# A change to a kernel

A Trainium2 kernel in raw Bass. Each change is traced through the code before it is run; then its result is given, and at the end why.

## The inputs

From the reference program:

~~~python
D_MODEL = 1024
BATCH = 1
SEQ = 512
DEPTH = 1
DEC_BATCH = 8
DEC_SEQ = 1
PAST_LEN = 2048
PAGE_SIZE = 128
F32 = jnp.float32
EPS = 1e-6
N_META = 16
N_BRANCH = 4
BRANCH_W = D_MODEL // N_BRANCH
HA = 4
DVA = BRANCH_W // HA
DQA = DVA // 2
QBLK = 128
HB = 4
DKB = BRANCH_W // HB
DVB = BRANCH_W // HB
RET_CHUNK = 128
ROPE_BASE = 10000.0
WC = BRANCH_W
HC = 4
BWC = WC // HC
CONV_W = 4
LRU_C = 8.0
HD = 4
DVD = BRANCH_W // HD
DKD = DVD // 2
GLA_RANK = 16
GLA_TAU = 16.0
GLA_CHUNK = 16
N_GROUPS = 4
EXP_PER_GROUP = 4
N_EXPERTS = N_GROUPS * EXP_PER_GROUP
TOP_K_IN = 2
D_EXPERT = 256
SPLITS = (HA * 2 * DQA, HA * 2 * DQA, HA * DVA,
          HB * DKB, HB * DKB, HB * DVB, HB * DVB,
          WC, WC,
          HD * DKD, HD * DKD, HD * DVD, HD * DVD, GLA_RANK)
IN_W = sum(SPLITS)
kernel_name = 'hybrid_diffattn_retention_rglru_gla_hmoe_step'
~~~

## The kernel

This version passes the check below. Parts that the changes do not touch are left out, as marked.

~~~python
from contextlib import ExitStack
import concourse.bass as bass
from concourse import mybir
F32 = mybir.dt.float32
I32 = mybir.dt.int32
ALU = mybir.AluOpType
ACT = mybir.ActivationFunctionType
X = mybir.AxisListType.X
P = 128
DM = 1024
KT = DM // P
META, SEQ, DEC = 16, 512, 8
L = META + SEQ
T = L + DEC
HT = T // 2
N = SEQ + DEC
HN = N // 2
NB = 5
TAIL = L - 4 * P
H = 4
PAST, PAGE = 2048, 128
PAGES = PAST // PAGE
HALF = PAGES // 2
SLOTS = PAGES + 1
XT = L + 2 * DEC
NV = 2
# ... lines 27 to 32 stand in the diff
EPS = 1e-6
LAM0 = 0.8 - 0.6
NEG = -1.0e30
C_ID, C_PERM, C_B32, C_B64, C_ONE = 0, 128, 256, 384, 512
# ... lines 37 to 40 left out
C_MASK = C_DT + H * L
C_DEC = C_MASK + 144
# ... lines 43 to 49 stand in the diff
V_WA = V_ST + 64
V_WX = V_WA + 256
# ... lines 52 to 55 left out
PROJ = (["AQ0", "AQ1", "AK0", "AK1", "V0", "V1", "V2", "V3", "AMS0", "AMS1", "AMS2", "AMS3",
# ... lines 57 to 67 left out
N_IN = len(CHUNKS)
MERGES = [f"G{n}{m}" for n in "BC" for m in range(KT)] + [f"GD{m}" for m in range(KT)] + [f"GA{m}" for m in range(KT)]
# ... lines 70 to 76 stand in the diff
        def sem(name):
            return ctx.enter_context(nc.semaphore(name))
        def scratch(name, shape):
            return nc.dram_tensor(name, shape, F32, kind="Internal").ap()
# ... lines 81 to 87 stand in the diff
        ring = sb("ring", RING * WCH)
        sgd = sb("sgd", KT * N)
        qk = sb("qk", 8 * T)
        bg, cg, dr = sb("bg", 2 * T), sb("cg", 2 * T), sb("dr", 2 * T)
        cx = sb("cx", 2 * (L + 3))
        dqk = sb("dqk", 2 * XT)
        dv = sb("dv", 2 * XT)
        ea = sb("ea", NV * XT)
        vtok = sb("vtok", NB * 512)
        br = sb("br", 8 * N)
        kv = sb("kv", SLOTS * 256)
        tmp = sb("tmp", 4288)
        qb = sb("qb", 2144)
        sgt = sb("sgt", 2 * N)
# ... lines 102 to 107 stand in the diff
        def vv(at, n=1, rows=slice(0, P)):
            return vec[rows, at:at + n]
        def view(t, off, *dims):
            n = 1
            for d in dims:
                n *= d
            a = t[:, off:off + n]
            if len(dims) == 1:
                return a
            names = "abcd"[:len(dims)]
            return a.rearrange(f"p ({' '.join(names)}) -> p {' '.join(names)}", **dict(zip(names[1:], dims[1:])))
        ident = cc(C_ID, P)
        xnv, xraw = view(xn, 0, KT, T), view(tmp, 0, KT, T)
        tT = view(xn, 0, KT, N)
        aqk, bqk = view(qk, 0, 4, T), view(qk, 4 * T, 4, T)
        acc = view(qk, 0, KT, N)
# ... lines 124 to 134 left out
        asq, arr = view(tmp, 0, 4, T), view(tmp, 4 * T, 4, T)
# ... lines 136 to 150 left out
        sc = small[:, 136:200]
# ... lines 152 to 157 left out
        qk8 = sgt[0:DEC, 0:512]
        vb = view(tmp, 0, 2, NV, XT)
# ... lines 160 to 178 stand in the diff
        t8, t8_ev, s_qk, s_v = sem("t8"), sem("t8_ev"), sem("s_qk"), sem("s_v")
        sco, smx, sexp, scomb = sem("sco"), sem("smx"), sem("sexp"), sem("scomb")
        swt, swt_ev, sav, sav_ev = sem("swt"), sem("swt_ev"), sem("sav"), sem("sav_ev")
        rot_ok, conv_ok = sem("rot_ok"), sem("conv_ok")
        at_s, at_w, at_o, ob_ev = sem("at_s"), sem("at_w"), sem("at_o"), sem("ob_ev")
# ... lines 184 to 209 stand in the diff
            def __call__(self, ins):
                self.n += 1
                ins.then_inc(self.s, 1)
# ... lines 213 to 215 left out
        def fold(a, w):
            return a.rearrange("p (a b) -> p a b", a=2)
        POOL_OUTS = 4
        @block.sync
        def _(sp):
            def reader_done(c):
                name = CH[c]
                if name in MERGES and name[1] != "D":
                    sp.wait_ge(pj, AT["P" + name[1:]] + 1)
# ... lines 225 to 231 stand in the diff
                name = CH[c]
                if c >= RING:
                    reader_done(c - RING)
                if name in CHUNKS:
                    src, n = w_in[c], 1024
                elif name in MERGES:
                    src, n = w_mg[c - N_IN], 1280
                elif name.startswith("DP"):
                    src, n = w_dp[int(name[2])], 1024
                else:
                    src, n = w_out[int(name[2])], 1024
# ... lines 243 to 319 left out
            while c < len(CH):
# ... lines 321 to 355 stand in the diff
                pe.wait_ge(w_ld[c % RING], 16 * (c // RING + 1))
            def wsl(c, k, n=P):
                s = c % RING * WCH
                return ring[:, s + k * P:s + k * P + n]
            def free(t):
                if t >= 2:
                    pe.wait_ge(pj_free, t - 1)
# ... lines 363 to 603 left out
            for m in range(KT):
# ... lines 605 to 607 left out
                if m == 0:
                    pe.wait_ge(br_ok, 3)
# ... lines 610 to 613 left out
            stat("DOS", cc(C_B32, P), [osq[:, t, :] for t in range(2)], HN)
            pe.wait_ge(br_ok, 4)
# ... lines 616 to 681 stand in the diff
            act.dma_start(cst[:, :], const_d).then_inc(ld_c, 16)
            act.dma_start(vec[:, :], vec_d).then_inc(ld_v, 16)
            act.wait_ge(ld_x, 16)
            for k in range(KT):
                if k >= 2:
                    act.wait_ge(xms, k - 1)
                act.activation(view(kv, (k % 2) * T, T), xraw[:, k, :], ACT.Square).then_inc(x_sq, 1)
            act.wait_ge(ld_c, 16)
            act.wait_ge(ld_v, 16)
            eps = cc(C_EPS)
# ... lines 692 to 867 left out
            for g in range(2):
                act.activation(osq[:, g, :], brv[:, 6 + g, :], ACT.Square).then_inc(d_sq, 1)
            copy("DOS", osd[:, 0, :], HN, ACT.Sqrt, bias=eps, scale=0.5)
            for m in range(KT):
                i = 3 * KT + m
                act.wait_ge(mg_used, i - 1)
# ... lines 874 to 900 stand in the diff
            tt, ts, stt = dve.tensor_tensor, dve.tensor_scalar, dve.scalar_tensor_tensor
# ... lines 902 to 905 left out
            dve.tensor_reduce(sc[:, 1:3], lp, X, ALU.add).then_inc(par, 1)
# ... lines 907 to 950 left out
            def combine(s):
# ... lines 952 to 961 left out
                stt(prb[:, s % 2, 0, 0:n], prb[:, s % 2, 0, 0:n], r[:, 0:1], prb[:, s % 2, 1, 0:n], ALU.mult, ALU.subtract)\
                   .then_inc(scomb, 1)
# ... lines 964 to 969 stand in the diff
                dve.wait_ge(pj_free, AT[f"ROT{i}"] + 1)
                link(tt(rot[:, i % 2, :], rot[:, i % 2, :], cc(C_SIN, T), ALU.mult))
                link(tt(bqk[:, i, :], bqk[:, i, :], cc(C_COS, T), ALU.mult))
                tt(bqk[:, i, :], bqk[:, i, :], rot[:, i % 2, :], ALU.add).then_inc(rot_ok, 1)
            def conv(t):
                dve.wait_ge(pj_free, AT[f"CX{t}"] + 1)
# ... lines 976 to 1090 left out
            def a_norm():
                for t in range(2):
                    dve.wait_ge(pj_free, AT[f"AOS{t}"] + 1)
                    link(dve.reciprocal(osd[:, t, :], osd[:, t, :]))
                    ins = stt(brv[:, t, :], brv[:, t, :], sc[:, 22:23], osd[:, t, :], ALU.mult, ALU.mult)
# ... lines 1096 to 1100 left out
            dve.wait_ge(pj_free, AT["DOS"] + 1)
            link(dve.reciprocal(osd[:, 0, :], osd[:, 0, :]))
            for g in range(2):
# ... lines 1104 to 1118 stand in the diff
            link(tt(l_, ps[R, 6, 0:NB * 32].rearrange("p (b n) -> p b n", b=NB)[:, :, 0:20],
                    vec[R, V_RB:V_RB + 20].unsqueeze(1).to_broadcast([RB, NB, 20]), ALU.add))
            r = [rt[R, i, :, :] for i in range(20)]
            one = [rt[R, i, :, 0:1] for i in range(20)]
# ... lines 1123 to 1130 left out
            tt(r[0], gl, one[2].to_broadcast([RB, NB, 4]), ALU.subtract).then_inc(r1, 1)
            link(tt(r[3], gl, one[2].to_broadcast([RB, NB, 4]), ALU.is_equal))
            first_of(r[4], r[3], one[5])
# ... lines 1134 to 1140 stand in the diff
            link(dve.tensor_reduce(r[7], ge.rearrange("p b g e -> p b e g"), X, ALU.add))
# ... lines 1142 to 1146 left out
            tt(one[1], one[12], one[8], ALU.subtract).then_inc(r1, 1)
            link(tt(r[13], r[11], one[12].to_broadcast([RB, NB, 4]), ALU.is_equal))
            first_of(r[14], r[13], one[5])
            dve.wait_ge(r2, 2)
            link(ts(one[15], one[1], 1.0, None, ALU.add))
# ... lines 1152 to 1180 stand in the diff
            pool.memset(cxv[:, :, 0:3], 0.0)
            pool.memset(dqv[:, L:XT:2], 0.0)
            pool.memset(dkv[:, L:XT:2], 1.0)
            pool.memset(dvv[:, :, L:XT:2], 0.0)
# ... lines 1185 to 1190 stand in the diff
            pool.dma_start(o["v"][0:4 * P, :].rearrange("(b p) c -> p b c", p=P), vt[:, 0:4, 0:256]).then_inc(outs, 16)
            pool.dma_start(o["v"][4 * P:T, :], vt[0:T - 4 * P, 4, 0:256]).then_inc(outs, 16)
            pool.wait_ge(la_e, NV)
            for i in range(NV):
                ins = pool.memset(ea[:, i * XT:i * XT + 1], 0.0)
            ins.then_inc(ea_ok, 1)
# ... lines 1197 to 1233 left out
            pool.wait_ge(g_st, GROUPS)
# ... lines 1235 to 1240 stand in the diff
    import numpy as np
# ... lines 1242 to 1250 left out
    pos = np.concatenate([np.arange(L), np.full(DEC, PAST)]).astype(np.float32)
# ... lines 1252 to 1261 left out
    for b in range(NB):
        for h in range(H):
            at = np.minimum(b * P + p, L - 1)
            c[:, C_DEC + b * H + h] = np.exp((L - 1 - at) * lgam[h])
    for t in range(2):
# ... lines 1267 to 1274 stand in the diff
    import concourse.bacc as bacc
# ... lines 1276 to 1285 left out
    w_in = np.concatenate([aq, ak, av, bv, bq, bk, bg_, cx_, cg_, dq, dk, dv_, dr_], 1)
    w_in = w_in.reshape(KT, P, N_IN, P).transpose(2, 1, 0, 3).reshape(N_IN, P, 1024)
# ... lines 1288 to 1290 left out
    wbt = wb.reshape(4, 2, P, KT, P).transpose(0, 3, 2, 1, 4)
# ... lines 1292 to 1303 stand in the diff
    v[:, V_N1:V_N1 + 8], v[:, V_N2:V_N2 + 8] = cols(a["norm1"][0]), cols(a["norm2"][0])
# ... lines 1305 to 1309 left out
    for at, name in ((V_CB, "conv_b"), (V_BA, "lru_ba"), (V_BX, "lru_bx"), (V_LL, "lru_lam")):
# ... lines 1311 to 1317 left out
    for at, name in ((V_WA, "lru_wa"), (V_WX, "lru_wx")):
# ... lines 1319 to 1327 left out
    vcache = a["cache_v_a"][0].reshape(-1, PAGE, 256)
# ... lines 1329 to 1335 stand in the diff
        arrays["in_" + name] = arr
        args.append(nc.dram_tensor("in_" + name, arr.shape, mybir.dt.from_np(arr.dtype), kind="ExternalInput").ap())
    o = {k: nc.dram_tensor("out_" + k, s, F32, kind="ExternalOutput").ap() for k, s in _OUT.items()}
# ... lines 1339 to 1345 stand in the diff
    g = r["gla"]
# ... lines 1347 to 1353 left out
    return tuple(np.ascontiguousarray(t) for t in outs)
~~~

## The check

Each version is built for the chip and then run in the instruction-level simulator with its race detector on. The run must end, and the outputs must be finite and agree with the reference within bounds. A version can fail by a data race, a semaphore race, a deadlock, NaN or inf, wrong values, a read of memory that it has not written, or a refusal by the build. The simulator fills memory that was never written with NaN and refuses most reads of bytes that still belong to an earlier tile.

## Change 1, to the kernel above

~~~diff
--- before.py
+++ after.py
@@ -27,6 +27,8 @@
 GROUPS = 64 // NV
 NE = 16
 PAIRS = NE // 2
+OVER = 8
+ROWS = (NE + OVER) * P
 RB = N // NB
 WCH = 1280
 RING = 6
@@ -43,7 +45,9 @@
 C_GAM = C_DEC + NB * H
 C_NEW = C_GAM + 2
 C_EPS = C_NEW + 1
-C_W = C_EPS + 1
+C_LT = C_EPS + 1
+C_IO = C_LT + P
+C_W = C_IO + 16
 V_N1, V_N2, V_QN, V_KN, V_AN, V_RN, V_GN = 0, 8, 16, 17, 18, 19, 20
 V_CW, V_CB, V_BA, V_BX, V_LL, V_GB, V_BM, V_RB = 22, 30, 32, 34, 36, 38, 39, 71
 V_LAM, V_ST = 91, 219
@@ -70,7 +74,7 @@
 BR = {"A": 0, "B": 2, "C": 4, "D": 6}
 CH = CHUNKS + MERGES + ["DP0", "DP1"] + [f"WO{m}" for m in range(KT)]
 CAT = {name: i for i, name in enumerate(CH)}
-def program(nc, w_in, w_mg, w_dp, w_out, w_ex, xT_d, const_d, vec_d, ret0_d, gla0_d, kc, vc, pt, o):
+def program(nc, w_in, w_mg, w_dp, w_out, w_13, w_2, x_d, n2_d, xT_d, const_d, vec_d, ret0_d, gla0_d, kc, vc, pt, o):
     with ExitStack() as ctx:
         def sb(name, cols, dt=F32):
             return ctx.enter_context(nc.sbuf_tensor(name, [P, cols], dt))
@@ -81,7 +85,8 @@
         scr_qk = scratch("scr_qk", (DEC, 512))
         scr_v = scratch("scr_v", (DEC, 512))
         scr_dv = scratch("scr_dv", (256, XT))
-        scr_gate = scratch("scr_gate", (NE, N))
+        scr_x = scratch("scr_x", (ROWS, DM))
+        scr_y = scratch("scr_y", (ROWS, DM))
         cst = sb("cst", C_W)
         vec = sb("vec", V_W)
         xn = sb("xn", KT * T)
@@ -102,6 +107,7 @@
         g0 = sb("g0", 512)
         small = sb("small", 200)
         pts = ctx.enter_context(nc.sbuf_tensor("pts", [1, DEC * PAGES], I32))
+        itab = ctx.enter_context(nc.sbuf_tensor("itab", [P, 10 + OVER + 1], I32))
         ps = ctx.enter_context(nc.psum_tensor("ps", [P, 8, 512], F32))
         def cc(at, n=1, rows=slice(0, P)):
             return cst[rows, at:at + n]
@@ -160,19 +166,31 @@
         pbv = view(tmp, 2 * NV * XT, 2, NV, L)
         dg = view(sgd, 0, 2, T)
         das = sgt[0:16, 0:T]
-        hres = view(tmp, 0, KT, N)
-        sq = view(br, 0, KT, N)
-        hh = view(br, 0, 4, N)
-        gbc = view(br, 4 * N, 2, N)
-        si, rstd = view(sgd, 0, 2, N), view(sgd, 2 * N, N)
-        lg = view(sgd, 3 * N, NB, 20)
-        gate = view(sgd, 3 * N + 100, NB, NE)
-        rt = view(sgd, 3 * N + 180, 20, NB, 4)
-        gT = sgt[0:NE, 0:N]
+        hres = [view(tmp, b * DM, DM)[0:RB] for b in range(4)] + [bg[0:RB, 0:DM]]
+        tk = [view(xn, b * DM, DM)[0:RB] for b in range(4)] + [cg[0:RB, 0:DM]]
+        tT = view(qk, 0, KT, N)
+        n2row = dqk[0:RB, 0:DM]
+        lg = view(ea, 0, NB, 20)
+        rt = view(ea, 100, 20, NB, 4)
+        f1, f2, sel, pos = [view(dr, 80 * i, NB, 4, 4) for i in range(4)]
+        tot = view(dr, 320, NB, NE)
+        ecnt, eov, eend, edel = [view(dr, 400 + 16 * i, NE) for i in range(4)]
+        ecmp = view(dr, 464, OVER, NE)
+        pos_f, tab_f = view(dr, 600, 10), view(dr, 610, OVER + 1)
+        w13b = [view(kv, 0, KT, 512), view(br, 0, KT, 512)]
+        w2b = [view(sgd, 0, 2, DM), view(sgd, 2048, 2, DM)]
+        xe = [view(ring, DM * i, DM) for i in range(2)]
+        xeT = [view(ring, 2 * DM + DM * i, KT, P) for i in range(2)]
+        yb = [view(ring, 4 * DM + DM * i, 2, 512) for i in range(2)]
+        si = [view(ring, 6 * DM + 256 * i, 256) for i in range(2)]
+        hm = [view(ring, 6 * DM + 512 + 256 * i, 256) for i in range(2)]
+        hT = [view(cx, 256 * i, 2, P) for i in range(2)]
+        y1 = [view(kv, b * DM, DM)[0:RB] for b in range(4)] + [view(xn, 0, DM)[0:RB]]
+        y2 = [view(br, b * DM, DM)[0:RB] for b in range(4)] + [view(xn, DM, DM)[0:RB]]
         w_ld = [sem(f"w_ld{i}") for i in range(RING)]
         ld_x, ld_c, ld_v, ld_pt, ld_g0 = sem("ld_x"), sem("ld_c"), sem("ld_v"), sem("ld_pt"), sem("ld_g0")
         ld_rs, ld_q = sem("ld_rs"), sem("ld_q")
-        x_sq, x_used = sem("x_sq"), sem("x_used")
+        x_sq = sem("x_sq")
         xms, xsd, xn_ok = sem("xms"), sem("xsd"), sem("xn_ok")
         pj, pj_free = sem("pj"), sem("pj_free")
         a_sq, a_ok = sem("a_sq"), sem("a_ok")
@@ -184,26 +202,36 @@
         kt_t, kd_ok, st_mm, st_ev = sem("kt_t"), sem("kd_ok"), sem("st_mm"), sem("st_ev")
         rs_ok, ro_mm, b_raw = sem("rs_ok"), sem("ro_mm"), sem("b_raw")
         b_cen, b_sq, br_ok = sem("b_cen"), sem("b_sq"), sem("br_ok")
-        c_par, c_act, c_q, c_ok, c_out = sem("c_par"), sem("c_act"), sem("c_q"), sem("c_ok"), sem("c_out")
+        c_par, c_act, c_q, c_out = sem("c_par"), sem("c_act"), sem("c_q"), sem("c_out")
         mg, mg_used = sem("mg"), sem("mg_used")
         kv_ld = [sem("kv_ld0"), sem("kv_ld1")]
         k_used, v_used = sem("k_used"), sem("v_used")
         s_mx, s_mxt, s_mx1, s_mxm, s_sub, s_exp, s_sum, s_tot, s_w = [sem(f"smp{i}") for i in range(9)]
-        s_av, a_raw, a_osq = sem("s_av"), sem("a_raw"), sem("a_osq")
-        la_z, la_e, la_m, dg_in, s_dv = sem("la_z"), sem("la_e"), sem("la_m"), sem("dg_in"), sem("s_dv")
+        a_raw, a_osq = sem("a_raw"), sem("a_osq")
+        la_z, la_e, la_m, s_dv = sem("la_z"), sem("la_e"), sem("la_m"), sem("s_dv")
         vb_ld = [sem("vb_ld0"), sem("vb_ld1")]
         vb_s0, g_scan, g_st, g_p, g_mm = sem("vb_s0"), sem("g_scan"), sem("g_st"), sem("g_p"), sem("g_mm")
         d_raw, d_sq = sem("d_raw"), sem("d_sq")
         wo, wo_free, ld_x2 = sem("wo"), sem("wo_free"), sem("ld_x2")
-        h_sq, n2, n2_sd, t_ok = sem("h_sq"), sem("n2"), sem("n2_sd"), sem("t_ok")
-        lgm, r1, r2, g_ok, g_t, g_ev = sem("lgm"), sem("r1"), sem("r2"), sem("g_ok"), sem("g_t"), sem("g_ev")
-        s_gate, gb_ld = sem("s_gate"), sem("gb_ld")
-        e_h1, e_s, e_h3, e_t, e_h, e_y, e_acc = [sem(f"e_{k}") for k in ("h1", "s", "h3", "t", "h", "y", "acc")]
+        wo_rd = [sem("wo_rd0"), sem("wo_rd1")]
+        ld_n2, h_sq, n2_sd, t_ok = sem("ld_n2"), sem("h_sq"), sem("n2_sd"), sem("t_ok")
+        tt_t, tt_a, tt_d, lgm = sem("tt_t"), sem("tt_a"), sem("tt_d"), sem("lgm")
+        r1, r2, sel_ok, rank_ok, idx_ok = sem("r1"), sem("r2"), sem("sel_ok"), sem("rank_ok"), sem("idx_ok")
+        zero_ok, zeroed, xs_ok = sem("zero_ok"), sem("zeroed"), sem("xs_ok")
+        m_w13, m_w2 = [sem("m_w13_0"), sem("m_w13_1")], [sem("m_w2_0"), sem("m_w2_1")]
+        m_xe, m_yst = [sem("m_xe0"), sem("m_xe1")], [sem("m_yst0"), sem("m_yst1")]
+        m_t, m_tev, m_h1, m_si, m_h = sem("m_t"), sem("m_tev"), sem("m_h1"), sem("m_si"), sem("m_h")
+        m_ht, m_htev, m_y, m_ya, m_yd = sem("m_ht"), sem("m_htev"), sem("m_y"), sem("m_ya"), sem("m_yd")
+        o_go, o_ld, o_t, o_tev, o_h1 = sem("o_go"), sem("o_ld"), sem("o_t"), sem("o_tev"), sem("o_h1")
+        o_si, o_h, o_ht, o_htev, o_y, o_ya, o_yd, o_st = [sem(f"o_{k}") for k in ("si", "h", "ht", "htev", "y", "ya", "yd", "st")]
+        yg, y_ok = [sem(f"yg{b}") for b in range(NB)], sem("y_ok")
         dch, ach, pch, outs = sem("dch"), sem("ach"), sem("pch"), sem("outs")
         y_out = sem("y_out")
         kv0, ea_ok, rst_out, rs_out = sem("kv0"), sem("ea_ok"), sem("rst_out"), sem("rs_out")
-        k_out, par, lam_e, c_st, d_sd = sem("k_out"), sem("par"), sem("lam_e"), sem("c_st"), sem("d_sd")
+        k_out, par, lam_e, c_st = sem("k_out"), sem("par"), sem("lam_e"), sem("c_st")
         block = ctx.enter_context(nc.Block())
+        def on_rows(idx):
+            return bass.IndirectOffsetOnAxis(ap=idx, axis=0)
         class Chain:
             def __init__(self, eng, s):
                 self.eng, self.s, self.n = eng, s, 0
@@ -225,7 +253,7 @@
                 elif name.startswith("DP"):
                     sp.wait_ge(pj, AT[f"PD{4 * int(name[2]) + 3}"] + 1)
                 elif name.startswith("WO"):
-                    sp.wait_ge(wo, int(name[2]) + 1)
+                    sp.wait_ge(wo_rd[int(name[2])], 1)
                 else:
                     sp.wait_ge(pj, AT[name] + 1)
             def chunk(c):
@@ -321,35 +349,44 @@
                 chunk(c)
                 c += 1
             sp.wait_ge(g_mm, GROUPS)
-            sp.dma_start(hres, xT_d[:, :, META:T]).then_inc(ld_x2, 16)
-            def expert(p, q):
-                s = q % RING
-                src = w_ex[p, q] if isinstance(p, int) else w_ex[bass.ds(p, 1), q, :, :].rearrange("a p n -> (a p) n")
-                sp.dma_start(ring[:, s * WCH:s * WCH + 1024], src).then_inc(w_ld[s], 16)
-            def second_half(p):
-                for q in range(6, 12):
-                    sp.wait_ge(e_h3 if q % 2 else e_h1, p * 4 + (q - 6) // 2 + 1)
-                    expert(p, q)
-            for q in range(6):
-                sp.wait_ge(wo, q + 3)
-                expert(0, q)
-            with sp.Fori(0, PAIRS - 1) as p:
-                second_half(p)
-                sp.wait_ge(s_gate, 16)
-                sp.dma_start(gbc, scr_gate[bass.ds(p * 2, 2), :].partition_broadcast(P)).then_inc(gb_ld, 16)
-                for q in range(6):
-                    if q < 2:
-                        sp.wait_ge(e_h3 if q % 2 else e_h1, p * 4 + 4)
-                    else:
-                        sp.wait_ge(e_y, p * KT + 2 * q - 2)
-                    expert(p + 1, q)
-            second_half(PAIRS - 1)
-            sp.wait_ge(e_h, 4 * (PAIRS - 1))
-            sp.dma_start(gbc, scr_gate[2 * PAIRS - 2:2 * PAIRS, :].partition_broadcast(P)).then_inc(gb_ld, 16)
-            for m in range(KT):
-                sp.wait_ge(e_acc, KT * (PAIRS - 1) + m + 1)
-                sp.dma_start(o["y"][:, m, :], hres[:, m, :]).then_inc(y_out, 16)
-            sp.wait_ge(y_out, 16 * KT)
+            for b in range(NB):
+                sp.dma_start(hres[b], x_d[b * RB:(b + 1) * RB, :]).then_inc(ld_x2, 16)
+            sp.dma_start(n2row, n2_d.partition_broadcast(RB).rearrange("p a n -> p (a n)")).then_inc(ld_n2, 16)
+            sp.wait_ge(br_ok, 4)
+            sp.dma_start(w13b[0], w_13[0]).then_inc(m_w13[0], 16)
+            sp.wait_ge(pj, len(PROJ))
+            sp.dma_start(w13b[1], w_13[1]).then_inc(m_w13[1], 16)
+            sp.wait_ge(mg_used, 4 * KT)
+            for i in range(2):
+                sp.dma_start(w2b[i], w_2[i]).then_inc(m_w2[i], 16)
+            sp.wait_ge(xs_ok, 16 * 2 * NB)
+            for i in range(2):
+                sp.dma_start(xe[i], scr_x[i * P:(i + 1) * P, :]).then_inc(m_xe[i], 16)
+            with sp.Fori(1, PAIRS) as q:
+                for s in range(2):
+                    i = q * 2 + s
+                    sp.wait_ge(m_h1, i - 1)
+                    sp.dma_start(w13b[s], w_13[bass.ds(i, 1), :, :, :].rearrange("a p k n -> (a p) k n")).then_inc(m_w13[s], 16)
+                    sp.wait_ge(m_t, i - 1)
+                    sp.dma_start(xe[s], scr_x[bass.ds(i * P, P), :]).then_inc(m_xe[s], 16)
+                    sp.wait_ge(m_y, i - 1)
+                    sp.dma_start(w2b[s], w_2[bass.ds(i, 1), :, :, :].rearrange("a p k n -> (a p) k n")).then_inc(m_w2[s], 16)
+            sp.wait_ge(idx_ok, 1)
+            n_over = sp.value_load(itab[0:1, 10 + OVER:11 + OVER], min_val=0, max_val=OVER)
+            with sp.If(n_over > 0):
+                sp.wait_ge(m_h1, NE)
+                sp.wait_ge(m_y, NE)
+                sp.wait_ge(m_t, NE)
+                with sp.Fori(0, n_over) as i:
+                    sp.wait_ge(o_go, i + 1)
+                    e = sp.value_load(itab[0:1, bass.ds(i + 10, 1)], min_val=0, max_val=NE - 1)
+                    sp.dma_start(w13b[0], w_13[bass.ds(e, 1), :, :, :].rearrange("a p k n -> (a p) k n")).then_inc(o_ld, 16)
+                    sp.dma_start(w2b[0], w_2[bass.ds(e, 1), :, :, :].rearrange("a p k n -> (a p) k n")).then_inc(o_ld, 16)
+                    sp.dma_start(xe[0], scr_x[bass.ds(i * P + NE * P, P), :]).then_inc(o_ld, 16)
+            for b in range(NB):
+                sp.wait_ge(y_ok, b + 1)
+                sp.dma_start(o["y"][b * RB:(b + 1) * RB, :], hres[b]).then_inc(y_out, 16)
+            sp.wait_ge(y_out, 16 * NB)
         @block.tensor
         def _(pe):
             def loaded(c):
@@ -616,66 +653,115 @@
             for m in range(KT):
                 branch_tile("D", m)
             pe.wait_ge(mg_used, 4 * KT)
-            for m in range(KT):
-                c = CAT[f"WO{m}"]
+            pe.wait_ge(pj_free, len(PROJ))
+            for c8 in range(8):
+                half, kp = c8 // 4, c8 % 4
+                c = CAT[f"WO{c8}"]
                 loaded(c)
-                if m == 0:
-                    pe.wait_ge(pj_free, len(PROJ))
-                if m >= 4:
-                    pe.wait_ge(wo_free, m - 3)
-                for h in range(2):
-                    for k in range(KT):
-                        mm = pe.matmul(ps[:, 2 * (m % 4) + h, 0:HN], wsl(c, k), acc[:, k, h * HN:(h + 1) * HN],
-                                       start=(k == 0), stop=(k == KT - 1))
-                mm.then_inc(wo, 1)
-            pe.wait_ge(wo_free, KT)
-            for m in range(KT):
-                pe.wait_ge(h_sq, m + 1)
-                for h in range(2):
-                    mm = pe.matmul(ps[:, h, 0:HN], cc(C_ONE, P), sq[:, m, h * HN:(h + 1) * HN],
-                                   start=(m == 0), stop=(m == KT - 1))
-            mm.then_inc(n2, 1)
-            pe.wait_ge(t_ok, KT)
+                for kk in range(2):
+                    k = 2 * kp + kk
+                    for b in range(NB):
+                        if k == 0 and half and b >= 3:
+                            pe.wait_ge(wo_free, b - 2)
+                        s0 = c % RING * WCH + kk * 512
+                        mm = pe.matmul(ps[0:RB, (half * NB + b) % 8, :], acc[:, k, b * RB:(b + 1) * RB],
+                                       ring[:, s0:s0 + 512], start=(k == 0), stop=(k == KT - 1))
+                        if k == KT - 1:
+                            mm.then_inc(wo, 1)
+                if c8 < len(CH) - RING - CAT["WO0"]:
+                    mm.then_inc(wo_rd[c8], 1)
+            pe.wait_ge(wo_free, 2 * NB)
             for b in range(NB):
+                pe.wait_ge(t_ok, b + 1)
+                if b >= 2:
+                    pe.wait_ge(tt_a, b - 1)
+                    pe.wait_ge(tt_d, b - 1)
+                for k in range(KT):
+                    mm = pe.transpose(ps[:, 2 * (b % 2) + k // 4, (k % 4) * P:(k % 4) * P + RB], tk[b][:, k * P:(k + 1) * P],
+                                      cst[0:RB, C_ID:C_ID + RB])
+                mm.then_inc(tt_t, 1)
+            for b in range(NB):
+                pe.wait_ge(tt_a, b + 1)
+                pe.wait_ge(tt_d, b + 1)
                 for k in range(KT):
                     mm = pe.matmul(ps[0:RB, 6, b * 32:b * 32 + 20], tT[:, k, b * RB:(b + 1) * RB],
                                    vv(V_RW + 20 * k, 20), start=(k == 0), stop=(k == KT - 1))
             mm.then_inc(lgm, 1)
-            def pair_of_experts(p, first=False):
-                def chunk_loaded(q):
-                    pe.wait_ge(w_ld[q % RING], 16 * (len(CH) // RING + q // RING + 1) + p * 32)
-                for ef in range(4):
-                    for three in range(2):
-                        q = 2 * ef + three
-                        chunk_loaded(q)
-                        pe.wait_ge(e_t if three else e_s, p * 4 + ef)
-                        for h in range(2):
-                            for k in range(KT):
-                                s = q % RING * WCH + k * P
-                                mm = pe.matmul(ps[:, 2 * three + h, 0:HN], ring[:, s:s + P], tT[:, k, h * HN:(h + 1) * HN],
-                                               start=(k == 0), stop=(k == KT - 1))
-                        mm.then_inc(e_h3 if three else e_h1, 1)
-                if first:
-                    pe.wait_ge(g_ok, 1)
-                    for b in range(NB):
-                        mm = pe.transpose(ps[0:NE, 4 + b // 4, (b % 4) * RB:(b % 4 + 1) * RB], gate[0:RB, b, :],
-                                          cst[0:RB, C_ID:C_ID + RB])
-                    mm.then_inc(g_t, 1)
-                    pe.wait_ge(g_ev, 1)
-                pe.wait_ge(e_h, p * 4 + 4)
-                for m in range(KT):
-                    chunk_loaded(8 + m // 2)
-                    if m >= 2:
-                        pe.wait_ge(e_acc, p * KT + m - 1)
-                    for h in range(2):
-                        for k in range(4):
-                            s = (8 + m // 2) % RING * WCH + ((m % 2) * 4 + k) * P
-                            mm = pe.matmul(ps[:, 4 + 2 * (m % 2) + h, 0:HN], ring[:, s:s + P],
-                                           hh[:, k, h * HN:(h + 1) * HN], start=(k == 0), stop=(k == 3))
-                    mm.then_inc(e_y, 1)
-            pair_of_experts(0, first=True)
-            with pe.Fori(1, PAIRS) as p:
-                pair_of_experts(p)
+            pe.wait_ge(sel_ok, 1)
+            selm = sel[0:RB].rearrange("p b g e -> p (b g e)")
+            pe.matmul(ps[0:RB, 4, 0:NB * NE], cst[0:RB, C_LT:C_LT + RB], selm, start=True, stop=True)
+            pe.matmul(ps[:, 5, 0:NB * NE], cst[0:RB, C_ONE:C_ONE + P], selm, start=True, stop=True).then_inc(rank_ok, 1)
+            def rows_T(s):
+                for k in range(KT):
+                    mm = pe.transpose(ps[:, k // 4, (k % 4) * P:(k % 4 + 1) * P], xe[s][:, k * P:(k + 1) * P], ident)
+                return mm
+            def hidden(s):
+                for k in range(KT):
+                    mm = pe.matmul(ps[:, 2 + s, :], xeT[s][:, k, :], w13b[s][:, k, :], start=(k == 0), stop=(k == KT - 1))
+                return mm
+            def hidden_T(s):
+                for f in range(2):
+                    mm = pe.transpose(ps[:, 4 + s, f * P:(f + 1) * P], hm[s][:, f * P:(f + 1) * P], ident)
+                return mm
+            def outputs(s):
+                for n in range(2):
+                    for f in range(2):
+                        mm = pe.matmul(ps[:, 6 + n, :], hT[s][:, f, :], w2b[s][:, f, n * 512:(n + 1) * 512],
+                                       start=(f == 0), stop=(f == 1))
+                return mm
+            def step(q, s, last=False):
+                i, o_ = q * 2 + s, 1 - s
+                def end_h():
+                    pe.wait_ge(m_h, i)
+                    hidden_T(o_).then_inc(m_ht, 1)
+                def end_y():
+                    pe.wait_ge(m_htev, i)
+                    pe.wait_ge(m_w2[o_], q * 16 + 16 * s)
+                    if not (isinstance(i, int) and i < 2):
+                        pe.wait_ge(m_ya, i - 1)
+                        pe.wait_ge(m_yd, i - 1)
+                    outputs(o_).then_inc(m_y, 1)
+                first = isinstance(i, int) and i == 0
+                if not first:
+                    end_h()
+                pe.wait_ge(m_tev, i + 1)
+                pe.wait_ge(m_w13[s], q * 16 + 16)
+                hidden(s).then_inc(m_h1, 1)
+                if not last:
+                    pe.wait_ge(m_xe[o_], q * 16 + 16 * s + 16)
+                    rows_T(o_).then_inc(m_t, 1)
+                if not first:
+                    end_y()
+            pe.wait_ge(m_xe[0], 16)
+            rows_T(0).then_inc(m_t, 1)
+            step(0, 0)
+            step(0, 1)
+            with pe.Fori(1, PAIRS - 1) as q:
+                step(q, 0)
+                step(q, 1)
+            step(PAIRS - 1, 0)
+            step(PAIRS - 1, 1, last=True)
+            pe.wait_ge(m_h, NE)
+            hidden_T(1).then_inc(m_ht, 1)
+            pe.wait_ge(m_htev, NE)
+            pe.wait_ge(m_w2[1], 16 * PAIRS)
+            pe.wait_ge(m_ya, NE - 1)
+            pe.wait_ge(m_yd, NE - 1)
+            outputs(1).then_inc(m_y, 1)
+            pe.wait_ge(idx_ok, 1)
+            n_over = pe.value_load(itab[0:1, 10 + OVER:11 + OVER], min_val=0, max_val=OVER)
+            with pe.If(n_over > 0):
+                pe.wait_ge(m_ya, NE)
+                pe.wait_ge(m_yd, NE)
+                with pe.Fori(0, n_over) as i:
+                    pe.wait_ge(o_ld, i * 48 + 48)
+                    rows_T(0).then_inc(o_t, 1)
+                    pe.wait_ge(o_tev, i + 1)
+                    hidden(0).then_inc(o_h1, 1)
+                    pe.wait_ge(o_h, i + 1)
+                    hidden_T(0).then_inc(o_ht, 1)
+                    pe.wait_ge(o_htev, i + 1)
+                    outputs(0).then_inc(o_y, 1)
         @block.scalar
         def _(act):
             link = Chain(act, ach)
@@ -874,27 +960,66 @@
                 copy(f"PD{m}", ptv[:, i % 2, :], HN)
                 act.wait_ge(pj_free, AT[f"PD{m}"] + 1)
                 act.sem_inc(mg, 1)
-            for m in range(KT):
-                act.wait_ge(wo_free, m + 1)
-                act.activation(sq[:, m, :], hres[:, m, :], ACT.Square).then_inc(h_sq, 1)
-            act.wait_ge(n2, 1)
-            act.activation(fold(rstd, HN), ps[:, 0:2, 0:HN], ACT.Sqrt, bias=eps, scale=1.0 / DM).then_inc(n2_sd, 1)
+            for b in range(NB):
+                act.wait_ge(wo_free, NB + b + 1)
+                if b:
+                    act.wait_ge(h_sq, b)
+                act.activation(sgt[0:RB, 0:DM], hres[b], ACT.Square, accum_out=sc[0:RB, 40 + b:41 + b]).then_inc(h_sq, 1)
+            act.wait_ge(h_sq, NB)
+            act.activation(sc[0:RB, 45:50], sc[0:RB, 40:45], ACT.Sqrt, bias=cst[0:RB, C_EPS:C_EPS + 1], scale=1.0 / DM)\
+               .then_inc(n2_sd, 1)
+            for b in range(NB):
+                act.wait_ge(tt_t, b + 1)
+                act.activation(tT[:, 0:4, b * RB:(b + 1) * RB],
+                               ps[:, 2 * (b % 2), :].rearrange("p (k n) -> p k n", n=P)[:, :, 0:RB], ACT.Copy).then_inc(tt_a, 1)
             act.wait_ge(r1, 1)
             act.activation(rt[0:RB, 0, :, :], rt[0:RB, 0, :, :], ACT.Exp).then_inc(r2, 1)
             act.wait_ge(r1, 2)
             act.activation(rt[0:RB, 1, :, 0:1], rt[0:RB, 1, :, 0:1], ACT.Exp).then_inc(r2, 1)
-            def silus(p):
-                for ef in range(4):
-                    act.wait_ge(e_h1, p * 4 + ef + 1)
-                    act.activation(fold(si[:, ef % 2, :], HN), ps[:, 0:2, 0:HN], ACT.Silu).then_inc(e_s, 1)
-            silus(0)
-            act.wait_ge(g_t, 1)
-            act.activation(gT[:, 0:4 * RB], ps[0:NE, 4, 0:4 * RB], ACT.Copy)
-            act.activation(gT[:, 4 * RB:N], ps[0:NE, 5, 0:RB], ACT.Copy).then_inc(g_ev, 1)
-            act.wait_ge(g_ev, 1)
-            act.dma_start(scr_gate[:, :], gT).then_inc(s_gate, 16)
-            with act.Fori(1, PAIRS) as p:
-                silus(p)
+            def rows_copy(s):
+                return act.activation(xeT[s].rearrange("p (a k) n -> p a (k n)", a=2), ps[:, 0:2, :], ACT.Copy)
+            def silu(s):
+                return act.activation(si[s], ps[:, 2 + s, 0:256], ACT.Silu)
+            def out_copy(s):
+                return act.activation(yb[s][:, 0, :], ps[:, 6, :], ACT.Copy)
+            def step(q, s, last=False):
+                i, o_ = q * 2 + s, 1 - s
+                act.wait_ge(m_h1, i + 1)
+                silu(s).then_inc(m_si, 1)
+                if not last:
+                    act.wait_ge(m_t, i + 2)
+                    rows_copy(o_).then_inc(m_tev, 1)
+                if isinstance(i, int) and i == 0:
+                    return
+                act.wait_ge(m_y, i)
+                if not (isinstance(i, int) and i < 3):
+                    act.wait_ge(m_yst[o_], q * 16 - (16 if s == 0 else 0))
+                out_copy(o_).then_inc(m_ya, 1)
+            act.wait_ge(m_t, 1)
+            rows_copy(0).then_inc(m_tev, 1)
+            step(0, 0)
+            step(0, 1)
+            step(1, 0)
+            step(1, 1)
+            with act.Fori(2, PAIRS - 1) as q:
+                step(q, 0)
+                step(q, 1)
+            step(PAIRS - 1, 0)
+            step(PAIRS - 1, 1, last=True)
+            act.wait_ge(m_y, NE)
+            act.wait_ge(m_yst[1], 16 * (PAIRS - 1))
+            out_copy(1).then_inc(m_ya, 1)
+            act.wait_ge(idx_ok, 1)
+            n_over = act.value_load(itab[0:1, 10 + OVER:11 + OVER], min_val=0, max_val=OVER)
+            with act.If(n_over > 0):
+                act.wait_ge(m_yst[0], 16 * PAIRS)
+                with act.Fori(0, n_over) as i:
+                    act.wait_ge(o_t, i + 1)
+                    rows_copy(0).then_inc(o_tev, 1)
+                    act.wait_ge(o_h1, i + 1)
+                    silu(0).then_inc(o_si, 1)
+                    act.wait_ge(o_y, i + 1)
+                    out_copy(0).then_inc(o_ya, 1)
         @block.vector
         def _(dve):
             link = Chain(dve, dch)
@@ -964,6 +1089,8 @@
             def av_copy(s):
                 h, i = s // 4, s % 4
                 dve.wait_ge(sav, s + 1)
+                if s == 0:
+                    dve.wait_ge(zeroed, 16 * (NE + 2 * OVER))
                 r = slice(64 * (h % 2), 64 * (h % 2) + 64)
                 dve.tensor_copy(brv[r, h // 2, P * i:P * (i + 1)], ps[r, 7, 384:512]).then_inc(sav_ev, 1)
             def rotate(i):
@@ -1104,15 +1231,21 @@
                 link(stt(brv[:, 6 + g, :], brv[:, 6 + g, :], vv(V_GN + g), osd[:, 0, :], ALU.mult, ALU.mult))
                 ins = tt(brv[:, 6 + g, :], brv[:, 6 + g, :], drv[:, g, META:T], ALU.mult)
             ins.then_inc(br_ok, 1)
-            dve.wait_ge(ld_x2, 16)
-            for m in range(KT):
-                dve.wait_ge(wo, m + 1)
-                b = 2 * (m % 4)
-                tt(fold(hres[:, m, :], HN), fold(hres[:, m, :], HN), ps[:, b:b + 2, 0:HN], ALU.add).then_inc(wo_free, 1)
+            dve.wait_ge(ld_x2, 16 * NB)
+            for half in range(2):
+                for b in range(NB):
+                    dve.wait_ge(wo, half * NB + b + 1)
+                    hb = hres[b][:, half * 512:half * 512 + 512]
+                    tt(hb, hb, ps[0:RB, (half * NB + b) % 8, :], ALU.add).then_inc(wo_free, 1)
             dve.wait_ge(n2_sd, 1)
-            link(dve.reciprocal(rstd, rstd))
-            for m in range(KT):
-                stt(tT[:, m, :], hres[:, m, :], vv(V_N2 + m), rstd, ALU.mult, ALU.mult).then_inc(t_ok, 1)
+            dve.wait_ge(ld_n2, 16)
+            link(dve.reciprocal(sc[0:RB, 45:50], sc[0:RB, 45:50]))
+            for b in range(NB):
+                stt(tk[b], hres[b], sc[0:RB, 45 + b:46 + b], n2row, ALU.mult, ALU.mult).then_inc(t_ok, 1)
+            for b in range(NB):
+                dve.wait_ge(tt_t, b + 1)
+                dve.tensor_copy(tT[:, 4:8, b * RB:(b + 1) * RB],
+                                ps[:, 2 * (b % 2) + 1, :].rearrange("p (k n) -> p k n", n=P)[:, :, 0:RB]).then_inc(tt_d, 1)
             dve.wait_ge(lgm, 1)
             R = slice(0, RB)
             l_ = lg[R, :, :]
@@ -1134,7 +1267,7 @@
             dve.wait_ge(r2, 1)
             link(dve.tensor_reduce(one[6], r[0], X, ALU.add))
             link(dve.reciprocal(one[6], one[6]))
-            ge = gate[R, :, :].rearrange("p b (g e) -> p b g e", g=4)
+            ge = f1[R]
             for b in range(NB):
                 ins = tt(ge[:, b, :, :], le[:, b, :, :], r[4][:, b, :].unsqueeze(2).to_broadcast([RB, 4, 4]), ALU.mult)
             link(ins)
@@ -1152,29 +1285,88 @@
             link(dve.reciprocal(one[15], one[15]))
             link(tt(one[15], one[15], one[6], ALU.mult))
             link(tt(one[16], one[15], one[1], ALU.mult))
-            link(tt(r[17], r[10], one[15].to_broadcast([RB, NB, 4]), ALU.mult))
-            link(tt(r[18], r[14], one[16].to_broadcast([RB, NB, 4]), ALU.mult))
-            link(tt(r[17], r[17], r[18], ALU.add))
+            for fx, oh in ((f1, r[10]), (f2, r[14])):
+                for b in range(NB):
+                    ins = tt(fx[R][:, b, :, :], oh[:, b, :].unsqueeze(1).to_broadcast([RB, 4, 4]),
+                             r[4][:, b, :].unsqueeze(2).to_broadcast([RB, 4, 4]), ALU.mult)
+                link(ins)
+            fl = [v[R].rearrange("p b g e -> p b (g e)") for v in (f1, f2, sel, pos)]
+            tt(fl[2], fl[0], fl[1], ALU.add).then_inc(sel_ok, 1)
+            dve.wait_ge(rank_ok, 1)
+            link(dve.tensor_copy(fl[3], ps[R, 4, 0:NB * NE].rearrange("p (b e) -> p b e", b=NB)))
+            link(dve.tensor_copy(tot, ps[:, 5, 0:NB * NE].rearrange("p (b e) -> p b e", b=NB)))
+            link(dve.tensor_copy(ecnt, tot[:, 0, :]))
+            for b in range(1, NB):
+                link(tt(fl[3][:, b, :], fl[3][:, b, :], ecnt[R], ALU.add))
+                link(tt(ecnt, ecnt, tot[:, b, :], ALU.add))
+            link(ts(eov, ecnt, float(P), None, ALU.is_gt))
+            for n in range(2, NB):
+                link(stt(eov, ecnt, float(n * P), eov, ALU.is_gt, ALU.add))
+            link(ts(edel, eov, 1.0, None, ALU.mult))
+            link(dve.tensor_tensor_scan(eend, cst[:, C_ONE:C_ONE + NE], edel, 0.0, ALU.mult, ALU.add))
+            link(tt(edel, eend, eov, ALU.subtract))
+            io = cst[:, C_IO:C_IO + NE]
+            link(tt(edel, edel, io, ALU.subtract))
+            link(ts(edel, edel, float(P), float((NE - 1) * P), ALU.mult, ALU.add))
             for b in range(NB):
-                ins = tt(ge[:, b, :, :], r[17][:, b, :].unsqueeze(1).to_broadcast([RB, 4, 4]),
-                         r[4][:, b, :].unsqueeze(2).to_broadcast([RB, 4, 4]), ALU.mult)
-            ins.then_inc(g_ok, 1)
-            with dve.Fori(0, PAIRS) as p:
-                for ef in range(4):
-                    dve.wait_ge(e_s, p * 4 + ef + 1)
-                    dve.wait_ge(e_h3, p * 4 + ef + 1)
-                    tt(fold(hh[:, ef, :], HN), fold(si[:, ef % 2, :], HN), ps[:, 2:4, 0:HN], ALU.mult).then_inc(e_t, 1)
-                    if ef == 3:
-                        dve.wait_ge(gb_ld, p * 16 + 16)
-                        for f in range(4):
-                            dve.wait_ge(e_t, p * 4 + f + 1)
-                            tt(hh[:, f, :], hh[:, f, :], gbc[:, f // 2, :], ALU.mult).then_inc(e_h, 1)
-                for m in range(KT):
-                    dve.wait_ge(e_y, p * KT + m + 1)
-                    b = 4 + 2 * (m % 2)
-                    if m == 0:
-                        dve.wait_ge(wo_free, KT)
-                    tt(fold(hres[:, m, :], HN), fold(hres[:, m, :], HN), ps[:, b:b + 2, 0:HN], ALU.add).then_inc(e_acc, 1)
+                link(stt(fl[2][:, b, :], fl[3][:, b, :], float(P), edel[R], ALU.is_ge, ALU.mult))
+                link(tt(fl[3][:, b, :], fl[3][:, b, :], fl[2][:, b, :], ALU.add))
+                link(stt(fl[3][:, b, :], io[R], float(P), fl[3][:, b, :], ALU.mult, ALU.add))
+            for n in range(2):
+                link(tt(fl[n], fl[n], fl[3], ALU.mult))
+                link(dve.tensor_reduce(pos_f[R, 5 * n:5 * n + 5], fl[n], X, ALU.add))
+            link(tt(ecmp, eend.unsqueeze(1).to_broadcast([P, OVER, NE]),
+                    io[:, 0:OVER].unsqueeze(2).to_broadcast([P, OVER, NE]), ALU.is_le))
+            link(dve.tensor_reduce(tab_f[:, 0:OVER], ecmp, X, ALU.add))
+            link(ts(tab_f[:, 0:OVER], tab_f[:, 0:OVER], float(NE - 1), None, ALU.min))
+            link(dve.tensor_copy(tab_f[:, OVER:OVER + 1], eend[:, NE - 1:NE]))
+            link(dve.tensor_copy(itab[R, 0:10], pos_f[R, :]))
+            dve.tensor_copy(itab[:, 10:11 + OVER], tab_f).then_inc(idx_ok, 1)
+            def h_mult(s):
+                return tt(hm[s], si[s], ps[:, 2 + s, 256:512], ALU.mult)
+            def hT_copy(s):
+                return dve.tensor_copy(hT[s].rearrange("p f n -> p (f n)"), ps[:, 4 + s, 0:256])
+            def out_copy(s):
+                return dve.tensor_copy(yb[s][:, 1, :], ps[:, 7, :])
+            def step(q, s):
+                i, o_ = q * 2 + s, 1 - s
+                if not (isinstance(i, int) and i == 0):
+                    dve.wait_ge(m_ht, i)
+                    hT_copy(o_).then_inc(m_htev, 1)
+                dve.wait_ge(m_si, i + 1)
+                h_mult(s).then_inc(m_h, 1)
+                if isinstance(i, int) and i == 0:
+                    return
+                dve.wait_ge(m_y, i)
+                if not (isinstance(i, int) and i < 3):
+                    dve.wait_ge(m_yst[o_], q * 16 - (16 if s == 0 else 0))
+                out_copy(o_).then_inc(m_yd, 1)
+            step(0, 0)
+            step(0, 1)
+            step(1, 0)
+            step(1, 1)
+            with dve.Fori(2, PAIRS) as q:
+                step(q, 0)
+                step(q, 1)
+            dve.wait_ge(m_ht, NE)
+            hT_copy(1).then_inc(m_htev, 1)
+            dve.wait_ge(m_y, NE)
+            dve.wait_ge(m_yst[1], 16 * (PAIRS - 1))
+            out_copy(1).then_inc(m_yd, 1)
+            n_over = dve.value_load(itab[0:1, 10 + OVER:11 + OVER], min_val=0, max_val=OVER)
+            with dve.If(n_over > 0):
+                dve.wait_ge(m_yst[0], 16 * PAIRS)
+                with dve.Fori(0, n_over) as i:
+                    dve.wait_ge(o_si, i + 1)
+                    h_mult(0).then_inc(o_h, 1)
+                    dve.wait_ge(o_ht, i + 1)
+                    hT_copy(0).then_inc(o_htev, 1)
+                    dve.wait_ge(o_y, i + 1)
+                    out_copy(0).then_inc(o_yd, 1)
+            for b in range(NB):
+                dve.wait_ge(yg[b], 32)
+                link(stt(hres[b], y1[b], one[15][:, b, :], hres[b], ALU.mult, ALU.add))
+                stt(hres[b], y2[b], one[16][:, b, :], hres[b], ALU.mult, ALU.add).then_inc(y_ok, 1)
         @block.gpsimd
         def _(pool):
             link = Chain(pool, pch)
@@ -1185,6 +1377,13 @@
             for i in range(NV):
                 pool.memset(ea[:, i * XT + L:(i + 1) * XT:2], 0.0)
             pool.memset(kvb[1][:, HALF, :], 0.0).then_inc(kv0, 1)
+            zero = br[:, 0:DM]
+            pool.memset(zero, 0.0).then_inc(zero_ok, 1)
+            pool.wait_ge(zero_ok, 1)
+            for i in range(NE + OVER):
+                pool.dma_start(scr_x[i * P:(i + 1) * P, :], zero).then_inc(zeroed, 16)
+            for i in range(NE, NE + OVER):
+                pool.dma_start(scr_y[i * P:(i + 1) * P, :], zero).then_inc(zeroed, 16)
             pool.wait_ge(a_ok, 4)
             pool.dma_start(o["k"], aqk[:, 2:4, :]).then_inc(k_out, 16)
             pool.wait_ge(s_v, 16)
@@ -1235,6 +1434,38 @@
             pool.dma_start(o["gla"], gst).then_inc(outs, 16)
             for m in range(KT):
                 merge(3 * KT + m, "D", m)
+            pool.wait_ge(idx_ok, 1)
+            pool.wait_ge(zeroed, 16 * (NE + 2 * OVER))
+            for n in range(2):
+                for b in range(NB):
+                    at = 5 * n + b
+                    pool.indirect_dma_start(out=scr_x, out_offset=on_rows(itab[0:RB, at:at + 1]),
+                                            in_=tk[b], in_offset=None).then_inc(xs_ok, 16)
+            def store(q, s):
+                i = q * 2 + s
+                pool.wait_ge(m_ya, i + 1)
+                pool.wait_ge(m_yd, i + 1)
+                dst = scr_y[i * P:(i + 1) * P, :] if isinstance(i, int) else scr_y[bass.ds(i * P, P), :]
+                pool.dma_start(dst, yb[s].rearrange("p a n -> p (a n)")).then_inc(m_yst[s], 16)
+            with pool.Fori(0, PAIRS) as q:
+                store(q, 0)
+                store(q, 1)
+            for s in range(2):
+                pool.wait_ge(m_yst[s], 16 * PAIRS)
+            n_over = pool.value_load(itab[0:1, 10 + OVER:11 + OVER], min_val=0, max_val=OVER)
+            with pool.If(n_over > 0):
+                pool.sem_inc(o_go, 1)
+                with pool.Fori(0, n_over) as i:
+                    pool.wait_ge(o_ya, i + 1)
+                    pool.wait_ge(o_yd, i + 1)
+                    pool.dma_start(scr_y[bass.ds(i * P + NE * P, P), :], yb[0].rearrange("p a n -> p (a n)")).then_inc(o_st, 16)
+                    pool.wait_ge(o_st, i * 16 + 16)
+                    pool.sem_inc(o_go, 1)
+            for b in range(NB):
+                for n, dst in ((0, y1[b]), (1, y2[b])):
+                    at = 5 * n + b
+                    pool.indirect_dma_start(out=dst, out_offset=None, in_=scr_y,
+                                            in_offset=on_rows(itab[0:RB, at:at + 1])).then_inc(yg[b], 16)
             for stored, n in ((k_out, 1), (rst_out, 1), (rs_out, 1), (outs, POOL_OUTS)):
                 pool.wait_ge(stored, 16 * n)
 def constants():
@@ -1267,8 +1498,10 @@
         c[:, C_GAM + t] = np.exp(lgam[2 * t + p // 64])
     c[1:, C_NEW] = NEG
     c[:, C_EPS] = EPS
+    c[:, C_LT:C_LT + P] = p[:, None] < p[None]
+    c[:, C_IO:C_IO + NE] = np.arange(NE)
     return c
-_OUT = {"y": (P, KT, N), "k": (P, 2, T), "v": (T, 256), "ret_p": (64, H, 64), "ret_s": (P, 2, DEC, 64),
+_OUT = {"y": (N, DM), "k": (P, 2, T), "v": (T, 256), "ret_p": (64, H, 64), "ret_s": (P, 2, DEC, 64),
         "c": (P, 2, 36), "gla": (P, 1 + DEC, 64)}
 def kernel(**inputs):
     import numpy as np
@@ -1292,12 +1525,9 @@
     both = np.concatenate([wm.reshape(4, KT, P, 1024), wbt.reshape(4, KT, P, 256)], 3)
     w_mg = np.concatenate([both["ABCD".index(n)] for n in "BCDA"])
     w_dp = wbt[3].reshape(2, 4, P, 256).transpose(0, 2, 1, 3).reshape(2, P, 1024)
-    w_out = a["w_out"][0].reshape(KT, P, KT, P).transpose(2, 1, 0, 3).reshape(KT, P, 1024)
-    w1 = a["ex_w1"][0].reshape(NE, KT, P, 2, P).transpose(0, 3, 2, 1, 4).reshape(NE, 2, P, 1024)
-    w3 = a["ex_w3"][0].reshape(NE, KT, P, 2, P).transpose(0, 3, 2, 1, 4).reshape(NE, 2, P, 1024)
-    w13 = np.stack([w1, w3], 2).reshape(PAIRS, 8, P, 1024)
-    w2 = a["ex_w2"][0].reshape(PAIRS, 4, P, 4, 2, P).transpose(0, 3, 2, 4, 1, 5).reshape(PAIRS, 4, P, 1024)
-    w_ex = np.concatenate([w13, w2], 1)
+    w_out = a["w_out"][0].reshape(4, 2, P, 2, 512).transpose(3, 0, 2, 1, 4).reshape(8, P, 1024)
+    w_13 = np.concatenate([a["ex_w1"][0].reshape(NE, KT, P, 256), a["ex_w3"][0].reshape(NE, KT, P, 256)], 3).transpose(0, 2, 1, 3)
+    w_2 = a["ex_w2"][0].reshape(NE, 2, P, DM).transpose(0, 2, 1, 3)
     x = np.concatenate([a["meta"], a["x_prompt"][0], a["x_sample"][:, 0]], 0)
     xT = x.T.reshape(KT, P, T).transpose(1, 0, 2)
     v = np.zeros((P, V_W), np.float32)
@@ -1329,7 +1559,8 @@
     pt = a["page_table"].reshape(1, -1)
     nc = bacc.Bacc("TRN2", target_bir_lowering=False, num_devices=1)
     arrays, args = {}, []
-    for name, arr in (("w_in", w_in), ("w_mg", w_mg), ("w_dp", w_dp), ("w_out", w_out), ("w_ex", w_ex), ("xT", xT),
+    for name, arr in (("w_in", w_in), ("w_mg", w_mg), ("w_dp", w_dp), ("w_out", w_out), ("w_13", w_13), ("w_2", w_2),
+                      ("x", x[META:]), ("n2", a["norm2"]), ("xT", xT),
                       ("const", constants()), ("vec", v), ("ret0", ret0), ("gla0", gla0), ("kc", kcache),
                       ("vc", vcache), ("pt", pt)):
         arr = np.ascontiguousarray(arr)
@@ -1339,7 +1570,7 @@
     program(nc, *args, o)
     res = run(nc, [arrays], core_ids=[0]).results[0]
     r = {k: np.asarray(res["out_" + k]).reshape(s) for k, s in _OUT.items()}
-    y = r["y"].transpose(2, 1, 0).reshape(N, DM)
+    y = r["y"]
     k = r["k"].transpose(2, 1, 0).reshape(T, H, 64)
     vv_ = r["v"].reshape(T, H, 64)
     c = r["c"].transpose(1, 0, 2).reshape(256, 36)
~~~

### Trace

1. Hunks in order.
- Constants: OVER=8, ROWS=24·128=3072, C_LT (128 columns), C_IO (16).
- Buffers: `scr_x`, `scr_y`, `itab` (19 int32). New views over tmp, bg, xn, cg, qk, dqk, ea, dr, kv, br, sgd, ring and cx.
- Semaphores: several dropped, about seventy new.
- SP: WO release by `wo_rd`, row loads, pair loop, overflow branch, y store.
- PE: row-major WO, transposes, router, rank, pipelined experts, overflow.
- ACT: Square with accumulator, copies, Silu steps.
- DVE: `zeroed` wait, residual, norm, positions, experts, combine.
- Pool: zero fill, scatter, stores, gathers.
- Host: `w_out`, `w_13`, `w_2`, `x`, `n2`, y layout.

2. View bounds. T=536, N=520, XT=544, RB=104. `tk` needs 4096 of xn's 4288; hres 4096 of 4288; bg/cg 1024 of 1072; tT 4160 of 4288; n2row 1024 of 1088. `rt` ends at 500 of 1088; dr at 619 of 1072. kv 4096 of 4352; br 4096 of 4160; sgd 4096 of 4160; ring 7168 of 7680; cx 512 of 1062. Growth is 144+19 words per partition. The full sum depends on unprinted constants (C_DT, V_W), so it cannot be formed.

3. Semaphore total. Adding the printed list gives 154, under the 256 the Trainium skill's overview gives per core. What the builder reserves is not printed. Dropped names such as `c_ok` are used in no printed line.

4. Zero source. `zero = br[:, 0:DM]` is columns 0..1023. brv tiles 2 and up start at 1040, so only A's tiles 0 and 1 overlap. `av_copy(0)` waits `zeroed` 16·32, and the fills number 24+8=32. Could this deadlock? Pool issues the fills before its wait on `a_ok`, so no. Other early users of br columns 0..1023 stand in left-out lines.

5. WO ring. Chunks reused inside CH are WO0 and WO1 only, since 8−RING=2; `wo_rd` has two entries and `c8 < 2` increments them. Does `mm.then_inc` double up with `wo`? k=7 occurs only at c8 3 and 7, so no.
 Banks: half 0 uses 0..4, half 1 uses 5,6,7,0,1. For b=3 and 4, `wo_free` ≥1 and ≥2 free banks 0 and 1. Each bank has a single accumulation group open. Host layout (half, kp, p, kk, 512) matches `kk * 512` and acc row k=2kp+kk.

6. Row loads. `ld_x2` totals 80 and DVE waits 80; `wait_ge(g_mm, GROUPS)` precedes them, so GLA inputs in dqk and products in tmp have been consumed. The places of osq, osd and ptv are left out and are not guessed. The w13b[0] load waits `br_ok` 4, w13b[1] waits all `pj`, and w2b waits `mg_used` 32, the last read of the sgd gates.

7. Norm. ACT waits `wo_free` NB+b+1, and `h_sq` b orders the rewrites of sgt. `accum_out` goes to sc 40..44, then Sqrt to 45..49. DVE waits `n2_sd` and `ld_n2`, and links the reciprocal before using it as a pointer scalar. tk[b] is token-major.
 PE transposes use banks 0..3; b≥2 waits both copies at b−1. ACT reads the even bank and DVE the odd one. Does tT overwrite acc while it is read? PE waited `wo_free` 10 first, which implies all WO matmuls finished.

8. Router. Logits go to bank 6, ranks to 4, totals to 5. `lhsT[k,m] = k<m` yields the exclusive rank. `rank_ok` sits on the second matmul; matmuls complete in program order by the TensorE page, so bank 4 is ready too. `ge` shares f1, but its readers precede and are linked before f1 is rewritten.

9. Positions. Rank r, expert e: r<128 gives 128e+r. For r≥128, edel=(start−e)·128+15·128, so the row is r+(15+start)·128. With r=128 and start=0 this is 2048, overflow row 0. Thresholds 128, 256, 384, 512 cover up to 520 tokens in one expert. Overflow tiles: k tiles need 128k+1 assignments; 1040 assignments allow at most 8, equal to OVER. `ecmp` counts ends ≤ j, giving the expert of tile j. itab columns 10..18 are nine, with the total at 18. Values stay below 3072, exact in fp32.

10. Scatter. Pool waits `idx_ok` and `zeroed`; the ten scatters go to distinct rows, since (expert, rank) is unique. SP waits `xs_ok` 160, the full sum. Could a detector treat the dynamic targets as the whole tensor? No printed line decides that; the real rows are disjoint.

11. Pipeline, SP. For i=2 it waits m_h1≥1, m_t≥1, m_y≥1: tile 0's readers. For i=15 it waits 14, covering tile 13, the same slot.
 PE at i=0: m_tev≥1, m_w13[0]≥16, hidden(0) to bank 2; m_xe[1]≥16, rows_T(1) to banks 0,1. At i=1: m_h≥1, hidden_T(0) to bank 4, hidden(1) to bank 3, m_xe[0]≥32 for tile 2, outputs(0) after m_w2[0]≥16. Middle i=6 (q=3): m_xe[1]≥64, tile 7 being slot 1's fourth load; m_w2[1]≥48 for tile 5, its third; m_ya≥5 frees bank 6 and m_yd≥5 bank 7. The last, outputs of tile 15, waits 128 on m_w2[1].
 Is bank 2+s free at tile i? m_h≥i implies the multiply of tile i−2 ended, and that multiply followed Silu.

12. Pipeline, ACT and DVE. yb at i=3 (tile 2, slot 0) waits m_yst[0]≥16, and i=4 (tile 3, slot 1) waits 16: the previous store in that slot. The final tile waits 112, seven stores. DVE copies hT(i−1) before waiting `m_si`, and PE needs m_htev i only after hidden(i), so no cycle forms. hT[o_] is rewritten after m_ht i, behind outputs(i−3) on PE. Silu precedes DVE's read of its bank through `m_si`; banks 6 and 7 go to different engines.

13. Overflow. `o_go` is 1 before the first trip, one more per trip after `o_st`. Three loads of 16 give `i * 48 + 48`. All engines branch on itab[0,18] after `idx_ok` or a later dependency; xeT[0], yb[0] and banks are free by the NE waits. With n_over=0 all skip together.

14. Gathers. Pool waits both m_yst at 128. y1 overwrites w13b[0], y2 overwrites w13b[1]: their hidden matmuls precede m_ya. xn regions held tk[0] and tk[1], whose scatters finished before any xe load. Unstored overflow rows of scr_y hold zero. `yg[b]` reaches 32, then two linked updates, y_ok, store; the row-major y needs no transpose.

15. Weighing. No printed line yields a fault. The riskiest new accesses are the early loads over kv, bg and dqk, whose neighbours are partly hidden, and zeroing br, closed by `dve.wait_ge(zeroed, 16 * (NE + 2 * OVER))`. A pass is expected, with a data race from a hidden alias as the runner-up.

Verdict before the run: it passes the check (chance of passing: 75 in 100).

### Result

The version passed the check.

## Why change 1 passed

A near version failed with a semaphore race:

~~~text
SemaphoreRace: DVE (I-8845) waits for semaphore $239 yg >= 32, which can be met by Pool (I-9273) (incremented it to 16), Pool (I-9276) (incremented it to 32) and also by Pool (I-9297) (incremented it to 144), Pool (I-9300) (incremented it to 160): on hardware the wait may pass after either.
~~~

From that version to this one (the hunks that bear on the fault; 2 others are left out):

~~~diff
--- before.py
+++ after.py
@@ -225,9 +225,9 @@
         o_go, o_ld, o_t, o_tev, o_h1 = sem("o_go"), sem("o_ld"), sem("o_t"), sem("o_tev"), sem("o_h1")
         o_si, o_h, o_ht, o_htev, o_y, o_ya, o_yd, o_st = [sem(f"o_{k}") for k in ("si", "h", "ht", "htev", "y", "ya", "yd", "st")]
-        yg, y_ok = sem("yg"), sem("y_ok")
+        yg, y_ok = [sem(f"yg{b}") for b in range(NB)], sem("y_ok")
         dch, ach, pch, outs = sem("dch"), sem("ach"), sem("pch"), sem("outs")
         y_out = sem("y_out")
         kv0, ea_ok, rst_out, rs_out = sem("kv0"), sem("ea_ok"), sem("rst_out"), sem("rs_out")
-        k_out, par, lam_e, c_st, d_sd = sem("k_out"), sem("par"), sem("lam_e"), sem("c_st"), sem("d_sd")
+        k_out, par, lam_e, c_st = sem("k_out"), sem("par"), sem("lam_e"), sem("c_st")
         block = ctx.enter_context(nc.Block())
         def on_rows(idx):
@@ -1365,5 +1365,5 @@
                     out_copy(0).then_inc(o_yd, 1)
             for b in range(NB):
-                dve.wait_ge(yg, 32 * (b + 1))
+                dve.wait_ge(yg[b], 32)
                 link(stt(hres[b], y1[b], one[15][:, b, :], hres[b], ALU.mult, ALU.add))
                 stt(hres[b], y2[b], one[16][:, b, :], hres[b], ALU.mult, ALU.add).then_inc(y_ok, 1)
@@ -1466,5 +1466,5 @@
                     at = 5 * n + b
                     pool.indirect_dma_start(out=dst, out_offset=None, in_=scr_y,
-                                            in_offset=on_rows(itab[0:RB, at:at + 1])).then_inc(yg, 16)
+                                            in_offset=on_rows(itab[0:RB, at:at + 1])).then_inc(yg[b], 16)
             for stored, n in ((k_out, 1), (rst_out, 1), (rs_out, 1), (outs, POOL_OUTS)):
                 pool.wait_ge(stored, 16 * n)
~~~

The near version broke in the final combine. Pool issues ten indirect gathers, two per token block, with no wait between them, and DVE uses block b before later blocks have landed.

`.then_inc(yg[b], 16)` with `dve.wait_ge(yg[b], 32)` keeps this right. Only two gathers touch each semaphore, and 32 is their full sum, so y1[b] and y2[b] must both be complete.

The near version had a single `yg` and waited `32 * (b + 1)`. Its message names the b=0 wait of 32. That wait can be met by the block 0 pair (I-9273 to 16, I-9276 to 32), but also by I-9297 (144) and I-9300 (160), which match block 4's pair out of 160.

The rule is in the message and in the Trainium skill's DMA page: completions of DMAs in flight are not ordered, and a wait for part of a shared semaphore's sum can be filled by a later DMA's increments. On a chip, block 0 could then read unlanded rows (not run).

The other shared counts are safe because the reader waits for the whole sum in flight: `xs_ok` 160, `zeroed` 512. In the overflow loop, `o_ld` counts 48 per trip, and `o_go` holds back the next trip's loads.

The trace in hindsight. The forecast was right. No step tested the deciding point. Step 14 notes that "`yg[b]` reaches 32" but never asks why there is one semaphore per block, and step 15 names the early loads and the br zeroing as riskiest.

Step 1 is false in "about seventy new". Counting the added names gives 49, `yg` counted as five. Step 13 credits the NE waits with freeing yb[0]; what frees it is the wait of ACT and DVE for `m_yst[0]` at `16 * PAIRS`, since its last reader is Pool's store. Step 3's 154 recounts correctly, as do the 32 fills, the at most 8 overflow tiles and the pipeline waits 64, 48, 112 and 128.

Steps 2, 4 and 6 rested partly on left-out lines. The pass settles step 2's open SBUF sum for the build. It settles the aliasing doubts of steps 4 and 6 and step 10's doubt about dynamic scatter targets for the simulator, but not for the chip.

To carry over. When a change adds several DMAs that are in flight together and a consumer proceeds piece by piece, check that each partial wait has its own semaphore. A shared one is sound only when every increment that the wait does not count is ordered after the wait or after the increments that it counts.
